# A change to a kernel

A Trainium2 kernel in raw Bass. Each change is traced through the code before it is run; then its result is given, and at the end why.

## The inputs

From the reference program:

~~~python
D_MODEL = 1024
BATCH = 1
SEQ = 512
DEPTH = 2
D_BRANCH = 512
M_HEADS = 4
M_HEAD_DIM = D_BRANCH // M_HEADS
M_CHUNK = 64
M_CONV = 4
R_BLOCKS = 8
R_BLOCK_DIM = D_BRANCH // R_BLOCKS
R_CONV = 4
R_C = 8.0
A_HEADS = 8
A_HEAD_DIM = D_BRANCH // A_HEADS
IDX_HEADS = 8
IDX_DIM = 64
TOPK_MAX = 256
Q_BLOCK = 128
ROPE_THETA = 10000.0
D_FF = 3 * D_MODEL
FFN_CONV = 3
EPS = 1e-6
IN_SPLITS = (
    2 * D_BRANCH,
    D_BRANCH,
    D_BRANCH,
    M_HEADS,
    M_HEADS,
    D_BRANCH,
    D_BRANCH,
    D_BRANCH,
    D_BRANCH,
    D_BRANCH,
    IDX_HEADS * IDX_DIM,
    IDX_DIM,
    IDX_HEADS,
    3 * D_MODEL,
)
N_IN = sum(IN_SPLITS)
CHUNK = 64
D_RWKV = D_MODEL // 2
HEAD_SIZE = 64
N_HEADS = D_RWKV // HEAD_SIZE
D_DECAY_LORA = max(32, int(round(1.8 * D_MODEL ** 0.5 / 32)) * 32)
D_AAA_LORA = max(32, int(round(1.8 * D_MODEL ** 0.5 / 32)) * 32)
D_MV_LORA = max(32, int(round(0.7 * D_MODEL ** 0.5 / 32)) * 32)
D_POOL = D_MODEL // 2
N_MOD = 6 * D_MODEL
def setup_inputs(seed=0):
    out = dict(first_inputs(seed))
    for name, value in second_inputs(seed + 1).items():
        if name != "x":
            out[name + "_2"] = value
    return out
def setup_inputs(seed=0):
    import zlib
    import numpy as np
    out = dict(_drawn_inputs(seed))
    spreads = {}
    factors = {'mlstm_conv_b': 5.5,
     'mlstm_i_bias': 64.0,
     'mlstm_norm': 5.305,
     'rglru_b_a': 44.713,
     'rglru_b_x': 23.775,
     'ffn_conv_b': 3.239,
     'norm_final': 2.729,
     'v_down_2': 2.987,
     'mu_v_2': 7.021,
     'w_up_2': 8.0,
     'a0_2': 8.0,
     'v0_2': 64.0,
     'v_up_2': 2.956,
     'k_k_2': 15.22,
     'k_a_2': 4.192,
     'lnx_g_2': 10.987,
     'lnx_b_2': 60.595,
     'pool_scale_2': 9.388,
     'norm_ffn': 4.118,
     'norm2_g_2': 3.491}
    for name, (base, spread) in spreads.items():
        noise = np.random.default_rng([zlib.crc32(name.encode()), seed]).standard_normal(out[name].shape)
        drawn = base * np.exp(spread * noise) if base else spread * noise
        out[name] = __import__('jax').numpy.asarray(drawn.astype(out[name].dtype))
    for name, factor in factors.items():
        out[name] = (out[name] * factor).astype(out[name].dtype)
    return out
~~~

## The kernel

This version passes the check below. Parts that the changes do not touch are left out, as marked.

~~~python
import math
from collections import namedtuple
from contextlib import ExitStack, contextmanager
import numpy as np
import concourse.bass as bass
from concourse import mybir
FP32 = mybir.dt.float32
FP32R = mybir.dt.float32r
ALU = mybir.AluOpType
ACT = mybir.ActivationFunctionType
AX = mybir.AxisListType
P = 128
D = 1024
S = 512
DEPTH = 2
KD = D // P
# ... lines 17 to 31 left out
CH = 64
NCH = S // CH
NP = 4
# ... lines 35 to 99 left out
ParamParts = namedtuple("ParamParts", "sp pe clear dve cols_ok")
# ... lines 101 to 106 left out
class Ring:
    def __init__(self, core):
        self.core = core
        self.raw = core.sb("w_raw", [P, 2, 2048])
        self.hi = core.sb("w_hi", [P, 2, 2048], FP32R)
        self.lo = core.sb("w_lo", [P, 2, 2048], FP32R)
# ... lines 113 to 133 left out
    def rest(self, dve, u, s, view):
        dve.wait_ge(self.rounded[s], u + 1)
        self.core.nc.vector.tensor_tensor(view(self.lo[:, s]), view(self.raw[:, s]),
                                          view(self.hi[:, s]).bitcast(FP32), ALU.subtract)\
# ... lines 138 to 142 left out
class Schedule:
# ... lines 144 to 167 left out
    def lo(self, dve, u, s):
        view = (lambda b: b)
        if isinstance(u, int):
            if u == self.end:
                return
            view = self.section(u).view[s]
        self.ring.rest(dve, u, s, view)
    def load(self, sp, names, more=True):
        at = [s.name for s in self.sections].index(names[0])
        secs = self.sections[at:at + len(names)]
        after = self.sections[at + len(names):at + len(names) + 1] if more else []
        for n, sec in enumerate(secs):
# ... lines 180 to 183 left out
            elif sec.pairs > 2:
# ... lines 185 to 193 left out
class Kernel:
# ... lines 195 to 204 left out
        self.core = core = Core(nc, ctx)
        self.ring = Ring(core)
        self.x = core.sb("x", [P, KD, S])
        self.hi = core.sb("act_hi", [P, KD, S], FP32R)
        self.lo = core.sb("act_lo", [P, KD, S], FP32R)
# ... lines 210 to 212 left out
        flat = core.sb("arena", [P, 52 * S + 16])
        self.arena = flat[:, 0:52 * S].rearrange("p (a n) -> p a n", n=S)
# ... lines 215 to 218 left out
        self.ps = ctx.enter_context(nc.psum_tensor("banks", [P, 8, S], FP32))
    def use(self, schedule):
        self.schedule = schedule
# ... lines 222 to 229 left out
    def col(self, name, j=0):
        buf, row, _ = self.param_at[name]
        return self.cols[:, buf, row + j:row + j + 1]
    def set_params(self, table):
        self.param_table, self.param_at, at = table, {}, [0, 0]
        for name, buf, views in table:
# ... lines 236 to 238 left out
    def params(self, bank=5):
        nc, core, ps = self.nc, self.core, self.ps
        zero, came, turned, cols_ok = (core.sem(self.tag + "rows_zero"), core.sem(self.tag + "param_in"),
                                       core.sem(self.tag + "param_t"), core.sem(self.tag + "cols_ok"))
# ... lines 243 to 258 left out
        def dve_part(dve):
            dve.wait_ge(turned, 1)
            nc.vector.tensor_copy(self.cols[:, :, :], ps[:, bank, 0:2 * P].rearrange("p (b n) -> p b n", b=2))\
                .then_inc(cols_ok, 1)
# ... lines 263 to 266 left out
        return ParamParts(sp_part, pe_part, clear_rows, dve_part, cols_ok)
# ... lines 268 to 271 left out
        ring, hi, lo = self.ring, self.hi, self.lo
# ... lines 273 to 294 left out
        ring, hi, lo = self.ring, self.hi, self.lo
# ... lines 296 to 303 left out
    def pe_token(self, pe, u):
        ring, hi, lo = self.ring, self.hi, self.lo
        for s in (0, 1):
# ... lines 307 to 309 left out
            for tt in range(ST):
                if s == 0:
                    pe.wait_ge(ring.bank_free[tt], u)
                rows = slice(tt * P, tt * P + P)
                out = self.ps[:, tt, s * SLOT:(s + 1) * SLOT]
# ... lines 315 to 317 left out
                if tt == 1:
                    last.then_inc(ring.tile[s], 1)
                if tt == ST - 1:
# ... lines 321 to 337 left out
    def six_dve(self, dve, n, j):
# ... lines 339 to 343 left out
        elif j in (1, 3):
# ... lines 345 to 361 left out
    def spread_pe(self, pe, n, rstd, bank, wait=True):
# ... lines 363 to 394 left out
    def normalise_dve(self, dve, n, gain, shift=None):
# ... lines 396 to 399 left out
        def lo_of(k):
            dve.wait_ge(n.hi, k + 1)
            hi = self.hi[:, k, :].bitcast(FP32)
            if shift is None:
                i = nc.vector.tensor_tensor(self.lo[:, k, :], tmp[k % 2], hi, ALU.subtract)
            else:
                i = nc.vector.scalar_tensor_tensor(self.lo[:, k, :], tmp[k % 2], shift(k), hi, ALU.add, ALU.subtract)
# ... lines 407 to 416 left out
        ring, nc, hi, lo = self.ring, self.nc, self.hi, self.lo
# ... lines 418 to 439 left out
        ring, nc, hi, lo = self.ring, self.nc, self.hi, self.lo
# ... lines 441 to 465 left out
    def pe_first_scaled(self, pe, u, n, order, between, spent):
        ring, nc, hi, lo = self.ring, self.nc, self.hi, self.lo
        for s in (0, 1):
# ... lines 469 to 471 left out
            for at, k in enumerate(order):
# ... lines 473 to 482 left out
                for t in (0, 1):
# ... lines 484 to 488 left out
                    elif s == 1 and t == 1:
# ... lines 490 to 493 left out
        ring, hi, lo = self.ring, self.hi, self.lo
# ... lines 495 to 511 left out
    def pe_second_plain(self, pe, u, order, spent):
        ring, hi, lo = self.ring, self.hi, self.lo
        for s in (0, 1):
# ... lines 515 to 520 left out
            for at, t in steps:
# ... lines 522 to 528 left out
                elif s == 1 and t == 1:
# ... lines 530 to 535 left out
    def merge(self, srcs, gate, acc_at, prod_at, out, first_bank=None, last_gates=None, conditions=None):
        nc, core, ring, ps, A = self.nc, self.core, self.ring, self.ps, self.arena
# ... lines 538 to 568 left out
        def pe_part(pe):
            for b in range(n_br):
# ... lines 571 to 574 left out
                for s in (0, 1):
# ... lines 576 to 578 left out
                    for t in range(4):
# ... lines 580 to 582 left out
                        elif first_made:
# ... lines 584 to 594 left out
        def dve_part(dve):
            def lo_of(b):
                dve.wait_ge(y_hi, b + 1 - first_made)
                hl = slice(4 * (b % 2), 4 * (b % 2) + 4)
                nc.vector.tensor_tensor(self.lo[:, hl, :], self.tiles(srcs[b], 4),
                                        self.hi[:, hl, :].bitcast(FP32), ALU.subtract).then_inc(y_lo, 1)
# ... lines 601 to 634 left out
class Outer:
# ... lines 636 to 657 left out
    def lo(self, dve, i, s):
        k = self.k
        dve.wait_ge(self.hi_ok, i * 2 + (s + 1))
        k.nc.vector.tensor_tensor(k.lo[:, self.at(i, s), :], self.source(i, s), k.hi[:, self.at(i, s), :].bitcast(FP32),
                                  ALU.subtract).then_inc(self.lo_ok, 1)
    def slot_pe(self, pe, i, s, first, left=None):
# ... lines 664 to 669 left out
        for kk in range(width):
            op = self.base + 2 * s + kk
            for m in (self.first_order if first and kk == 0 else range(KD)):
# ... lines 673 to 679 left out
                elif kk == width - 1 and m == KD - 1:
                    ins.then_inc(ring.done[s], 1)
                elif left is not None and kk == 0 and m == 1:
                    ins.then_inc(left, 1)
    def last_pe(self, pe, between):
# ... lines 685 to 689 left out
        for n, m in enumerate(self.order):
            cols = slice(m * P, m * P + P)
            for kk in (0, 1):
# ... lines 693 to 697 left out
                elif n == KD - 1 and kk == 1:
                    ins.then_inc(ring.done[s], 1)
                elif kk == 1:
# ... lines 701 to 732 left out
    def pe(self, pe, between):
        if not self.cut:
            self.early().pe(pe)
        if self.cut and self.stage:
            passed = self.k.core.sem("ring_passed")
            self.slot_pe(pe, self.pairs - 1, 0, False, passed)
            pe.wait_ge(passed, 5 * self.stage)
        else:
            self.slot_pe(pe, self.pairs - 1, 0, False)
        self.last_pe(pe, between)
# ... lines 743 to 808 left out
    def plain(self, gain, root_wide, conditions=None, places=range(KD)):
# ... lines 810 to 836 left out
        def dve_part(dve):
            def lo_of(i):
# ... lines 839 to 841 left out
                k.nc.vector.scalar_tensor_tensor(k.lo[:, at, :], k.x[:, m, :], gain(m), k.hi[:, at, :].bitcast(FP32),
                                                 ALU.mult, ALU.subtract).then_inc(n.lo, 1)
# ... lines 844 to 869 left out
    def scaled(self, gain, shift, root_wide, column_sums, column_at, shift_sums):
        k, n, last_u, last = self.k, self.n, self.u0 + self.pairs, self.pairs - 1
        nc, ps = k.nc, k.ps
# ... lines 873 to 901 left out
        def dve_part(dve):
            def lo_of(i):
                m = self.order[i]
                dve.wait_ge(n.hi, i + 1)
                nc.vector.scalar_tensor_tensor(k.lo[:, m, :], k.x[:, m, :], gain(m), k.hi[:, m, :].bitcast(FP32),
                                               ALU.mult, ALU.subtract).then_inc(n.lo, 1)
# ... lines 908 to 928 left out
    def norm_twice(self, nxt):
        k, n, last_u = self.k, self.n, self.u0 + self.pairs
        ps, nc = k.ps, k.nc
# ... lines 932 to 972 left out
        def final_x(dve):
            dve.wait_ge(n.spread, 2)
            for m in range(KD):
                g = nxt.col("first_gain", m)
# ... lines 977 to 981 left out
class First(Kernel):
# ... lines 983 to 1040 left out
    def token_half(self, pe, u, s, between={}):
# ... lines 1042 to 1044 left out
        for tt in range(ST):
            if s == 0:
                pe.wait_ge(ring.bank_free[tt], u)
            rows = slice(tt * P, tt * P + P)
            for k in range(KD):
                last = three_pass(self.nc, self.ps[:, tt, s * SLOT:(s + 1) * SLOT],
                                  (self.hi[:, k, rows], self.lo[:, k, rows]), (wh[:, k, :], wl[:, k, :]),
                                  k == 0, k == KD - 1)
            if tt == 1:
                last.then_inc(ring.tile[s], 1)
            if tt == ST - 1:
                last.then_inc(ring.done[s], 1)
            if tt in between:
                between[tt]()
# ... lines 1059 to 1070 left out
    def branch_inputs(self, n, rope_dram, small_dram, before, after=None, raw=None, late=None):
        nc, core, ring, ps, A = self.nc, self.core, self.ring, self.ps, self.arena
# ... lines 1073 to 1168 left out
        def spent_pe(pe):
# ... lines 1170 to 1174 left out
            for k in range(KD):
                for t in (0, 1):
# ... lines 1177 to 1181 left out
                    elif t == 1:
                        last.then_inc(spent, 1)
        def aw_pe(pe):
            pe.wait_ge(rows_ok, 2 if late else 1)
            for tt in range(ST):
                last = nc.tensor.transpose(ps[:, 6, 8 * tt:8 * tt + 8], aw_rows[:, tt * P:tt * P + P],
                                           self.c("ident")[64:72, 64:72])
            last.then_inc(aw_t, 1)
        def am_pe(pe):
            pe.wait_ge(am_rows, 1)
            for tt in range(ST):
                cols = slice(tt * P, tt * P + P)
                for i, r in ((0, R1), (4, R2)):
                    last = nc.tensor.transpose(ps[:, 6, tt * 8 + i:tt * 8 + i + 4], r[:, cols],
# ... lines 1196 to 1223 left out
        def value_pe(pe, h):
# ... lines 1225 to 1229 left out
            for tt in range(ST):
                for j in range(tt + 1):
                    lhs = prob[:, off[j] + (tt - j) * P:off[j] + (tt - j) * P + P]
                    last = nc.tensor.matmul(value_at[:, tt, 0:P + 1], lhs, self.values[:, j, h, :],
                                            start=(j == 0), stop=(j == tt))
# ... lines 1235 to 1245 left out
        def turn_pe(pe, h):
# ... lines 1247 to 1249 left out
            elif h == 3:
                pe.wait_ge(yt_used, 2)
            for tt in range(ST):
                last = nc.tensor.transpose(ps[:, turn_bank[h], tt * P:tt * P + P], num[:, h * ST + tt, :],
# ... lines 1254 to 1258 left out
        def late_turns_dve(dve):
            for h in (3, 2):
                dve.wait_ge(yt, h + 1)
                ts_(A[:, self.YA + h, :], ps[:, turn_bank[h], :], self.col("mlstm_norm", h), None, ALU.mult)\
# ... lines 1263 to 1356 left out
        def lru_gates_act(act, j):
# ... lines 1358 to 1362 left out
            for m, name in ((0, "lru_ba"), (1, "lru_bx")):
                for q in (0, 1):
                    r = slice(64 * q, 64 * q + 64)
                    ins = nc.scalar.activation(LT[m][r, :], ps[64 * m:64 * m + 64, 4 + q, :], ACT.Sigmoid,
                                               bias=self.col(name, j)[r, :])
# ... lines 1368 to 1387 left out
        def act_part(act):
# ... lines 1389 to 1495 left out
            for h in (0, 1):
# ... lines 1497 to 1501 left out
                nc.scalar.activation(A[:, self.YA + h, :], ps[:, turn_bank[h], :], ACT.Copy,
                                     scale=self.col("mlstm_norm", h)).then_inc(yt_used, 1)
# ... lines 1504 to 1506 left out
        tt_, ts_, stt_ = nc.vector.tensor_tensor, nc.vector.tensor_scalar, nc.vector.scalar_tensor_tensor
# ... lines 1508 to 1513 left out
        def forget_dve(dve):
# ... lines 1515 to 1526 left out
            stt_(R2, R0, -1.0, R0, ALU.mult, ALU.max).then_inc(neg_abs, 1)
        def running_dve(dve):
            dve.wait_ge(soft, 1)
            stt_(R0, R0, 0.0, R2, ALU.min, ALU.subtract)
# ... lines 1531 to 1533 left out
            tt_(R1, R1, R2, ALU.subtract)
# ... lines 1535 to 1545 left out
        def index_sum(dve, qt, hs):
            w = (qt + 1) * P
            total = A[:, self.SC + qt, 0:w]
            for h in hs:
# ... lines 1550 to 1554 left out
                else:
                    stt_(total, relu[c % 2][:, 0:w], g, total, ALU.mult, ALU.add).then_inc(relu_used, 1)
# ... lines 1557 to 1561 left out
        def conv_dve(dve, i, b, w, j, dst, taps, jw):
            dve.wait_ge(pad_ok, i)
            src = pad[b % 2]
            ts_(dst, src[:, 0:S], self.col(w + "_w", jw), self.col(w + "_b", j), ALU.mult, ALU.add)
            for t in range(1, taps):
                dve.drain()
                ins = stt_(dst, src[:, t:t + S], self.col(w + "_w", jw + t * self.conv_tiles[w]), dst,
                           ALU.mult, ALU.add)
            ins.then_inc(conv_ok, 1)
        def gap_dve(dve, h):
# ... lines 1572 to 1574 left out
            for j in range(ST):
                e = prob[:, off[j]:off[j] + S - j * P]
                ts_(e, ps[:, 7, j * P:S], am[:, j, h:h + 1], 0.0, ALU.subtract, ALU.max).then_inc(gap, 1)
        def prob_dve(dve, h):
            for j in range(ST):
# ... lines 1580 to 1585 left out
                stt_(e, score_at[j], SCALE, e, ALU.mult, ALU.mult).then_inc(p_ok, 1)
        def value_dve(dve, h):
# ... lines 1588 to 1596 left out
            stt_(head(rcp), head(den), -1.0, head(den), ALU.mult, ALU.max)
# ... lines 1598 to 1615 left out
        def lambda_dve(dve):
            lam = self.param("lambda")
            stt_(lru_c, lam, -1.0, lam, ALU.mult, ALU.max).then_inc(lam_neg, 1)
        def lru_constants(dve):
# ... lines 1620 to 1639 left out
            stt_(p2, p2, 2.0, p3, ALU.mult, ALU.add)
# ... lines 1641 to 1644 left out
        def lru_weight(dve, j):
# ... lines 1646 to 1653 left out
            stt_(t, y, 1.0, t, ALU.add, ALU.mult).then_inc(lru_w, 1)
# ... lines 1655 to 1664 left out
        def dve_part(dve):
# ... lines 1666 to 1679 left out
            if late:
# ... lines 1681 to 1690 left out
                for m in range(KD):
                    stt_(normed[m], self.x[:, m, :], late.gain(m), late.root_wide, ALU.mult, ALU.mult)\
# ... lines 1693 to 1695 left out
                for m in range(KD):
                    dve.wait_ge(n.hi, KD + m + 1)
                    tt_(self.lo[:, m, :], normed[m], self.hi[:, m, :].bitcast(FP32), ALU.subtract).then_inc(n.lo, 1)
# ... lines 1699 to 1807 left out
    def gates_attention(self):
        nc, core, ring, ps, A = self.nc, self.core, self.ring, self.ps, self.arena
# ... lines 1810 to 1825 left out
        def gate_steps(pe, first, count):
            for q in range(first, first + count):
# ... lines 1828 to 1838 left out
                elif i == 5 and b == 3 and k in (1, 3):
# ... lines 1840 to 1869 left out
        def att_pe(pe, n0):
            qt = order[n0]
            for h in range(A_HEADS):
# ... lines 1873 to 1878 left out
                elif n0:
# ... lines 1880 to 1892 left out
                elif n0:
# ... lines 1894 to 1971 left out
        def att_dve(dve, n0):
# ... lines 1973 to 2000 left out
            if n0 == 3:
                for s in (0, 1):
                    dve.wait_ge(half_hi, s + 1)
                    nc.vector.tensor_tensor(self.lo[:, 2 * s:2 * s + 2, :], self.tiles(self.YA + 2 * s, 2),
                                            self.hi[:, 2 * s:2 * s + 2, :].bitcast(FP32), ALU.subtract)\
# ... lines 2006 to 2028 left out
    def conditions(self, ada):
# ... lines 2030 to 2038 left out
        def add(dve, i):
# ... lines 2040 to 2042 left out
            elif i < 11:
# ... lines 2044 to 2055 left out
    def ffn_up(self, late, conditions, mod_at, params, down):
# ... lines 2057 to 2061 left out
        nc, core, ring, ps, A = self.nc, self.core, self.ring, self.ps, self.arena
# ... lines 2063 to 2071 left out
        def pe_part(pe):
            def between():
                params.pe(pe)
# ... lines 2075 to 2089 left out
        def gelu(act, i):
            for t in (0, 1):
# ... lines 2092 to 2095 left out
                elif isinstance(i, int) and i == LAST:
# ... lines 2097 to 2134 left out
        def dve_part(dve):
# ... lines 2136 to 2156 left out
            def lower(first, end):
                for at in range(first, end):
                    dve.wait_ge(n.hi, KD + at + 1)
                    nc.vector.tensor_tensor(self.lo[:, at, :], normed[at], self.hi[:, at, :].bitcast(FP32), ALU.subtract)\
# ... lines 2161 to 2217 left out
            params.dve(dve)
            self.schedule.lo(dve, u + LAST + 1, 1)
        def bank_ready(pe, m):
            if m < 4:
                pe.wait_ge(ring.bank_free[m], u + LAST + 1)
            elif m == 4:
                pe.wait_ge(mod_ok, 1)
            elif m == 5:
                pe.wait_ge(params.cols_ok, 1)
            elif m == 6:
# ... lines 2228 to 2230 left out
    def front(self, nxt, ada, mod_at):
        A = self.arena
        out = Outer(self, "o_", "w_out", 2, lambda i, s: self.tiles(8 + 4 * i + 2 * s, 2), base=4)
        def first_bank(pe, m):
            if m == 5:
                pe.wait_ge(self.core.sem("y_t_used"), 4)
            elif m == 6:
# ... lines 2238 to 2244 left out
        n1, late = out.plain(lambda k: self.col("norm_ffn", k), A[:, self.KI, :], conditions)
# ... lines 2246 to 2248 left out
        params = nxt.params()
        up = self.ffn_up(late, conditions, mod_at, params, self.down)
        early = self.down.early()
        def sp_part(sp):
            attention.sp(sp)
            self.load(sp, ["branch", "w_out"])
            params.sp(sp)
# ... lines 2256 to 2268 left out
        def dve_part(dve):
            attention.dve(dve)
            params.clear(dve)
# ... lines 2272 to 2277 left out
    def back_inputs(self, nxt, rope_scratch, small_dram):
        down = self.down
        down.settle()
        norm, late = down.plain(lambda k: nxt.col("norm_mix", k), self.arena[:, 24, :],
# ... lines 2282 to 2293 left out
class Second(Kernel):
# ... lines 2295 to 2369 left out
    def inputs(self, n, pool_w, lora_w, x_final, final_x=None):
        nc, core, ring, ps, A = self.nc, self.core, self.ring, self.ps, self.arena
# ... lines 2372 to 2390 left out
        def shift_dve(dve, n, b, mu, dst):
# ... lines 2392 to 2394 left out
            nc.vector.tensor_tensor(tmp[b % 2], before, z, ALU.subtract)
            dve.drain()
            nc.vector.scalar_tensor_tensor(dst, tmp[b % 2], mu, z, ALU.mult, ALU.add).then_inc(shift_ok, 1)
        def pool_out(act, g):
            act.wait_ge(pool_prod, g + 1)
            nc.scalar.activation(A[:, self.YB + g, :], ps[:, 4 + g, :], ACT.Copy,
                                 scale=self.col("pool_scale", g)).then_inc(pool_read, 1)
# ... lines 2402 to 2484 left out
        def pool_dve(dve, g):
# ... lines 2486 to 2498 left out
            nc.vector.tensor_tensor(out[:, 0:16], out[:, 0:16], pad[0][:, W:W + 16], ALU.subtract)
            nc.vector.scalar_tensor_tensor(out[:, 16:S], src[:, W + 16:W + S], 1.0 / 2 ** (g + 1),
                                           pad[0][:, W + 16:W + S], ALU.mult, ALU.subtract)
# ... lines 2502 to 2511 left out
        def dve_part(dve):
# ... lines 2513 to 2519 left out
            for b, name in enumerate(("mu_l0", "mu_l1", "mu_l2")):
                shift_dve(dve, b + 1, b, self.col(name), A[:, self.LORA + b, :])
# ... lines 2522 to 2534 left out
    def prepare(self, v_first):
        nc, core, ring, ps, A = self.nc, self.core, self.ring, self.ps, self.arena
# ... lines 2537 to 2573 left out
        def pe_part(pe):
# ... lines 2575 to 2605 left out
            for g in range(4):
                if g == 0:
                    pe.wait_ge(gg, 4)
                elif g == 1 and self.l:
                    pe.wait_ge(vv, 4)
                elif g == 2:
                    pe.wait_ge(root, 4)
                elif g == 3:
# ... lines 2614 to 2625 left out
        def act_part(act):
            for j in range(4):
# ... lines 2628 to 2630 left out
                nc.scalar.activation(T[0], ps[:, 4, :], ACT.Sigmoid, bias=self.col("w0", j)).then_inc(dec, 1)
                nc.scalar.activation(A[:, self.B + j, :], ps[:, 5, :], ACT.Sigmoid, bias=self.col("a0", j))\
                    .then_inc(aa, 1)
                if self.l:
                    act.wait_ge(lora_v, j + 1)
                    nc.scalar.activation(T[1], ps[:, 7, :], ACT.Sigmoid, bias=self.col("v0", j)).then_inc(vv, 1)
# ... lines 2637 to 2656 left out
        def dve_part(dve):
            ts_, tt_, stt_ = nc.vector.tensor_scalar, nc.vector.tensor_tensor, nc.vector.scalar_tensor_tensor
# ... lines 2659 to 2661 left out
            for j in range(4):
                r, kx, v, b, kk, g, vf = (A[:, x + j, :] for x in (self.R, self.K, self.V, self.B, self.KK,
                                                                   self.G, self.VF))
                ts_(kk, kx, self.col("k_k", j), None, ALU.mult)
# ... lines 2666 to 2671 left out
                if self.l:
                    tt_(X0, vf, v, ALU.subtract)
# ... lines 2674 to 2680 left out
                ts_(X0, b, 1.0, self.col("k_a", j), ALU.subtract, ALU.mult)
                dve.drain()
                stt_(kx, X0, 1.0, kx, ALU.add, ALU.mult)
                dve.drain()
                stt_(T[3], r, self.col("r_k", j), kx, ALU.mult, ALU.mult).then_inc(rk_ok, 1)
# ... lines 2686 to 2712 left out
    def turn_tokens(self, src, g, bank):
        for cc in (0, 1):
            for pr in range(NP):
                for h in (0, 1):
                    q = self.halves(h)
                    col = (cc * NP + pr) * CH
                    tok = (2 * g + cc) * CH
                    last = self.nc.tensor.matmul(self.ps[q, bank, col:col + CH], self.arena[q, src + pr, tok:tok + CH],
                                                 self.c("ident")[q, q], start=True, stop=True)
        return last
    def scan(self):
        nc, core, ps, A = self.nc, self.core, self.ps, self.arena
# ... lines 2725 to 2756 left out
        def pe_part(pe):
# ... lines 2758 to 2775 left out
            def output(g, cc, pr):
                tok = slice((2 * g + cc) * CH, (2 * g + cc) * CH + CH)
                for h in (0, 1):
                    q, col, o = self.halves(h), cols(cc, pr), quarter(pr)
                    nc.tensor.matmul(ps[q, Y_BANK, o], A[q, self.R + pr, tok], state[cc][q, o], start=True, stop=False)
                    nc.tensor.matmul(ps[q, Y_BANK, o], PKT[q, col], A[q, self.V_TM + g, col], start=False, stop=False)
                    last = nc.tensor.matmul(ps[q, Y_BANK, o], PBT[g % 2][q, col], U[q, o], start=False, stop=True)
                return last
            def right_side(g, cc, pr):
                tok = slice((2 * g + cc) * CH, (2 * g + cc) * CH + CH)
                for h in (0, 1):
                    q, col, o = self.halves(h), cols(cc, pr), quarter(pr)
                    nc.tensor.matmul(ps[q, S_BANK, o], A[q, self.KK + pr, tok], state[cc][q, o], start=True, stop=False)
                    last = nc.tensor.matmul(ps[q, S_BANK, o], AKT[q, col], A[q, self.V_TM + g, col],
# ... lines 2790 to 2800 left out
            def update(g, cc, pr):
                for h in (0, 1):
                    q, col = self.halves(h), cols(cc, pr)
                    nc.tensor.matmul(ps[q, S_BANK, quarter(pr)], A[q, self.KB_TM + g, col], A[q, self.V_TM + g, col],
                                     start=True, stop=False)
                    last = nc.tensor.matmul(ps[q, S_BANK, quarter(pr)], A[q, self.BB_TM + g, col],
# ... lines 2807 to 2847 left out
            for g in range(-1, 3):
# ... lines 2849 to 2854 left out
                for n in range(LAST + 1):
# ... lines 2856 to 2864 left out
                    elif n == 1:
# ... lines 2866 to 2869 left out
                    elif n == 2:
# ... lines 2871 to 2873 left out
                    elif n == 4:
# ... lines 2875 to 2885 left out
                    elif n == 0:
                        solve(g, 0)
                    elif n == 1:
# ... lines 2889 to 2894 left out
                    elif n == 2:
# ... lines 2896 to 2899 left out
                    elif n == 3:
# ... lines 2901 to 2977 left out
        def dve_part(dve):
            tt_, stt_ = nc.vector.tensor_tensor, nc.vector.scalar_tensor_tensor
# ... lines 2980 to 2983 left out
            def first_level(g):
# ... lines 2985 to 2989 left out
                tt_(both(first), four(self.c("ident2")), both(first), ALU.subtract)
# ... lines 2991 to 2999 left out
            def solution_mask(g):
                dve.wait_ge(a_ok, g + 1)
                for cc in (0, 1):
                    last = stt_(as3(half(PBT[g % 2], cc)), as3(ps[:, cc, 0:256]), -1.0,
# ... lines 3004 to 3019 left out
            def inverse_step(k, n, cc):
# ... lines 3021 to 3023 left out
                tt_(x, x, step, ALU.subtract).then_inc(x_ok, 1)
# ... lines 3025 to 3031 left out
            for g in range(-1, 3):
# ... lines 3033 to 3036 left out
                for n in range(LAST):
                    if g > 0 and n == 0:
                        output_mask(g)
                    elif g < 0 and n == 0:
                        key_mask(0)
                    elif g < 0 and n == 1:
                        output_mask(0)
                    elif g >= 0 and n == 1:
                        next_state(2 * g)
                    elif n == 3 and k < 3:
# ... lines 3047 to 3061 left out
                for cc in (0, 1):
                    dve.wait_ge(x_ps, 10 * k + 2 * LAST + cc + 1)
                    tt_(half(inverse, cc), XX[cc][:, 0:256], ps[:, w_bank[cc], 256:512], ALU.subtract).then_inc(final, 1)
# ... lines 3065 to 3069 left out
    def mixed(self):
        nc, core, ring, ps, A = self.nc, self.core, self.ring, self.ps, self.arena
# ... lines 3072 to 3085 left out
        def pe_part(pe):
# ... lines 3087 to 3089 left out
            for pr in range(NP):
                for c in range(NCH):
                    for h in (0, 1):
                        q = self.halves(h)
                        col = ((c % 2) * NP + pr) * CH
                        last = nc.tensor.matmul(ps[q, 4 + pr, c * CH:c * CH + CH],
                                                A[q, self.KB_TM + c // 2, col:col + CH],
# ... lines 3097 to 3101 left out
        def act_part(act):
# ... lines 3103 to 3117 left out
            for pr in range(NP):
                act.wait_ge(yt, pr + 1)
                nc.scalar.activation(A[:, self.R + pr, :], ps[:, 4 + pr, :], ACT.Identity,
                                     scale=self.col("lnx_g", pr), bias=self.col("lnx_b", pr)).then_inc(y_out, 1)
            act.wait_ge(sem("y_gated"), 1)
        def dve_part(dve):
# ... lines 3124 to 3139 left out
            for s in (0, 1):
                dve.wait_ge(half_hi, s + 1)
                nc.vector.tensor_tensor(self.lo[:, 2 * s:2 * s + 2, :], self.tiles(self.KK + 2 * s, 2),
                                        self.hi[:, 2 * s:2 * s + 2, :].bitcast(FP32), ALU.subtract).then_inc(half_lo, 1)
# ... lines 3144 to 3166 left out
    def gate_up(self, late, params, down):
        nc, core, ring, ps, A = self.nc, self.core, self.ring, self.ps, self.arena
# ... lines 3169 to 3177 left out
        def pe_part(pe):
# ... lines 3179 to 3182 left out
            self.pe_feature(pe, u + LAST, spent, (lambda: params.pe(pe)) if params else None)
# ... lines 3184 to 3210 left out
        def dve_part(dve):
            tt_, stt_ = nc.vector.tensor_tensor, nc.vector.scalar_tensor_tensor
            dve.sem_inc(used, 2)
            def normalised(at):
                m = order[at]
                stt_(normed[at], self.x[:, m, :], gain(m), root_wide, ALU.mult, ALU.mult).then_inc(n.normed, 1)
            def lower(at):
                dve.wait_ge(n.hi, KD + at + 1)
                stt_(self.lo[:, order[at], :], normed[at], shift(order[at]), self.hi[:, order[at], :].bitcast(FP32),
                     ALU.add, ALU.subtract).then_inc(n.lo, 1)
# ... lines 3221 to 3244 left out
            for t in (0, 1):
                dve.wait_ge(silu_ok, t + 1)
                stt_(A[:, self.HID + t, :], up[t], column(2 + t), g[t], ALU.add, ALU.mult).then_inc(used, 1)
# ... lines 3248 to 3253 left out
            if params:
                params.dve(dve)
# ... lines 3256 to 3260 left out
        def bank_ready(pe, m):
            if m < 4:
                pe.wait_ge(ring.bank_free[m], u + LAST + 1)
            elif m == 5 and params:
                pe.wait_ge(params.cols_ok, 1)
        down.bank_ready = bank_ready
        return Parts(None, pe_part, act_part, dve_part)
    def output(self, down, out):
        nc, core, ps, A = self.nc, self.core, self.ps, self.arena
# ... lines 3270 to 3317 left out
        def act_part(act):
            down.act(act)
            for m in range(KD):
# ... lines 3321 to 3324 left out
                nc.scalar.activation(self.x[:, m, :], self.x[:, m, :], ACT.Copy, scale=self.col("gain", m))\
# ... lines 3326 to 3359 left out
    def front(self, nxt, out_dram=None):
# ... lines 3361 to 3376 left out
        params = nxt.params() if nxt else None
        up = self.gate_up(late, params, self.down)
        after = self.down.early() if nxt else self.output(self.down, out_dram)
        def sp_part(sp):
# ... lines 3381 to 3389 left out
            if params:
                params.sp(sp)
# ... lines 3392 to 3406 left out
        def dve_part(dve):
            mixed.dve(dve)
            if params:
                params.clear(dve)
# ... lines 3411 to 3465 left out
def first_params(t, l):
    return [("norm_mix", 0, [tiled(t["norm_mix"][l])]),
# ... lines 3468 to 3478 left out
def second_params(t, l):
    mu = t["mu_shift_2"][l]
    params = [("ada_b", 0, [tiled(t["ada_b_2"][l])]), ("norm1", 0, [tiled(t["norm1_g_2"][l])]),
# ... lines 3482 to 3484 left out
    for name, key in (("w0", "w0_2"), ("a0", "a0_2"), ("k_k", "k_k_2"), ("k_a", "k_a_2"), ("lnx_g", "lnx_g_2"),
                      ("lnx_b", "lnx_b_2"), ("pool_scale", "pool_scale_2")):
        params.append((name, 0, [tiled(t[key][l])]))
    params.append(("v0", 0, [tiled(t["v0_2"][0])]))
    params.append(("r_k", 0, [t["r_k_2"][l].rearrange("(j h) n -> j (h n)", h=2)]))
    params.append(("norm2", 0, [tiled(t["norm2_g_2"][l])]))
    params.append(("gain", 0, [tiled(t["final_g_2"])]) if l else ("first_gain", 0, [tiled(t["norm_final"])]))
    return params
# ... lines 3493 to 3507 left out
        schedule = Schedule(f[0].ring, sections)
# ... lines 3509 to 3512 left out
        for k in g:
            k.kept_x, k.kept_pool = kept_x, kept_pool
        second_args = [dict(pool_w=t["pool_w_2"][l], v_first=v_first_scratch,
                            lora_w=(t["w_up_2"][l], t["a_up_2"][l], t["v_up_2"][0], t["g_up_2"][l]))
                       for l in range(DEPTH)]
        small = [(t["mlstm_i_bias"][l].rearrange("(h a) -> h a", a=1), t["mlstm_f_bias"][l].rearrange("(h a) -> h a", a=1),
                  t["rglru_w_a"][l], t["rglru_w_x"][l]) for l in range(DEPTH)]
        core = f[0].core
        mod_at = [f[0].small[:, 192 + 48 * l:240 + 48 * l] for l in range(DEPTH)]
        with nc.Block() as block:
            emit(core, block, opening(f[0], t["x"], t["positions"], t["c_2"], const_dram, rope_scratch, small[0]),
                 f[0].front(f[1], t["ada_w_2"][0], mod_at[0]))
            emit(core, block, f[0].back_inputs(f[1], rope_scratch, small[1]),
                 f[1].front(g[0], t["ada_w_2"][1], mod_at[1]))
            emit(core, block, f[1].back_scan(g[0], **second_args[0]), g[0].front(g[1]))
            emit(core, block, g[0].back_scan(g[1], **second_args[1]), g[1].front(None, out), last=True)
def tiled(v, p=P):
    return v.rearrange("(c p) -> c p", p=p)
def row(v):
    return v.rearrange("(a p) -> a p", a=1)
def opening(k, x_dram, pos_dram, c_dram, const_dram, rope_scratch, small_dram):
    nc, core, ps, A = k.nc, k.core, k.ps, k.arena
    ident_in, angles_in, const_in = core.sem("ident_in"), core.sem("angles_in"), core.sem("const_in")
    c_in = core.sem("c_in")
    x_in = [core.sem(f"x_in{t}") for t in range(ST)]
    ss_ok, mean_ok, root_ok, diag_ok, x_t = (core.sem("x_ss"), core.sem("x_mean"), core.sem("x_root"),
                                             core.sem("x_diag"), core.sem("x_t"))
    raw_t = core.sem("x_raw_t")
    ang, sin_ok, table_out = core.sem("angles"), core.sem("sines"), core.sem("table_out")
    table_ok, c_t, c_ok = core.sem("table_ok"), core.sem("condition_t"), core.sem("condition_ok")
    squares = A[:, 0:2, :].rearrange("p a n -> p (a n)")
    diag = A[:, 2, :].rearrange("p (t n) -> p t n", t=ST)
    xt = A[:, 28:36, :].rearrange("p (t k) n -> p t (k n)", t=ST)
    pos_i = A[:, 36, :].bitcast(mybir.dt.int32)
    a0, red, kq, cosr, over = (A[:, 37 + j, :] for j in range(5))
    table = A[:, 46:48, :]
    c_rows = A[0:8, 24, 0:P]
    rstd = k.small[:, 0:ST]
    bank_of = [1, 3, 0, 2, 4, 5, 6, 7]
    TWO_PI = 2 * math.pi
    C1 = 6.28125
    C2 = float(np.float32(np.round((TWO_PI - C1) * 2 ** 20) / 2 ** 20))
    C3 = float(np.float32(TWO_PI - C1 - C2))
    MAGIC = float(1.5 * 2 ** 23)
    PI_DOWN = float(np.nextafter(np.float32(math.pi), np.float32(0)))
    n = k.norm_sems("i_")
    params = k.params(1)
    u = k.u0["misc"]
    ident_end, freq_at = CONST_COLS["ident"][1], CONST_COLS["freq"][0]
    def keep_table(sp):
        sp.wait_ge(table_ok, 1)
        sp.dma_start(rope_scratch, table).then_inc(table_out, 16)
        sp.wait_ge(table_out, 16)
    def raw_pe(pe, tiles, banks):
        pe.wait_ge(const_in, 16)
        for m, b in zip(tiles, banks):
            for tt in range(ST):
                last = nc.tensor.transpose(ps[:, b, tt * P:tt * P + P], xt[:, tt, m * P:m * P + P], k.c("ident"))
            last.then_inc(raw_t, 1)
    def raw_act(act, tiles, banks):
        for m, b in zip(tiles, banks):
            act.wait_ge(raw_t, m + 1)
            nc.scalar.activation(k.x[:, m, :], ps[:, b, :], ACT.Copy).then_inc(n.x, 1)
    def raw_dve(dve, tiles, banks):
        for m, b in zip(tiles, banks):
            dve.wait_ge(raw_t, m + 1)
            nc.vector.tensor_copy(k.x[:, m, :], ps[:, b, :]).then_inc(n.x, 1)
    inputs = k.branch_inputs(n, rope_scratch, small_dram, None, keep_table, RawParts(raw_pe, raw_act, raw_dve))
    def sp_part(sp):
        def x_piece(t):
            sp.dma_start(xt[:, t, :], x_dram[0, t * P:t * P + P, :]).then_inc(x_in[t], 16)
        sp.dma_start(k.const[:, 0:ident_end], const_dram[:, 0:ident_end]).then_inc(ident_in, 16)
        sp.dma_start(k.const[:, freq_at:], const_dram[:, freq_at:]).then_inc(angles_in, 16)
        sp.dma_start(pos_i, pos_dram[0:1, :].broadcast_to([P, S])).then_inc(angles_in, 16)
        for t in range(ST):
            x_piece(t)
        k.schedule.load_pair(sp, k.schedule.sections[0], 0)
        sp.dma_start(k.const[:, ident_end:freq_at], const_dram[:, ident_end:freq_at]).then_inc(const_in, 16)
        inputs.sp(sp)
    def pe_part(pe):
# ... lines 3593 to 3605 stand in the diff
                    last.then_inc(x_t, 1)
        inputs.pe(pe)
    def act_part(act):
        def sum_of(t):
            act.wait_ge(x_in[t], 16)
            nc.scalar.activation(squares, xt[:, t, :], ACT.Square, accum_out=rstd[:, t:t + 1]).then_inc(ss_ok, 1)
        def root_of(t):
            act.wait_ge(mean_ok, t + 1)
            nc.scalar.activation(rstd[:, t:t + 1], rstd[:, t:t + 1], ACT.Sqrt).then_inc(root_ok, 1)
        act.dma_start(c_rows, tiled(c_dram[0])).then_inc(c_in, 16)
        params.sp(act)
        act.wait_ge(c_t, 1)
        nc.scalar.activation(k.small[:, 184:192], ps[:, 0, 0:8], ACT.Silu).then_inc(c_ok, 1)
        for t in range(ST):
            sum_of(t)
            act.drain()
# ... lines 3622 to 3634 stand in the diff
        def diagonal(t):
            r = rstd[:, t:t + 1]
            dve.wait_ge(ss_ok, t + 1)
            ts_(r, r, 1.0 / D, EPS, ALU.mult, ALU.add).then_inc(mean_ok, 1)
            dve.wait_ge(root_ok, t + 1)
            nc.vector.reciprocal(r, r)
            dve.drain()
            ts_(diag[:, t, :], k.c("ident"), r, None, ALU.mult).then_inc(diag_ok, 1)
        params.clear(dve)
        dve.wait_ge(angles_in, 32)
        nc.vector.tensor_copy(a0, pos_i)
        dve.drain()
        ts_(a0, a0, k.c("freq"), None, ALU.mult)
        dve.drain()
        ts_(kq, a0, 1.0 / TWO_PI, MAGIC, ALU.mult, ALU.add)
        dve.drain()
        ts_(kq, kq, MAGIC, None, ALU.subtract)
        dve.drain()
# ... lines 3653 to 3666 stand in the diff
        dve.drain()
        tt_(cosr, cosr, over, ALU.add)
        dve.drain()
# ... lines 3670 to 3681 stand in the diff
        inputs.dve(dve)
    return Parts(sp_part, pe_part, act_part, dve_part)
NAMES = ["x", "positions", "norm_mix", "w_in", "mlstm_conv_w", "mlstm_conv_b", "mlstm_i_bias", "mlstm_f_bias",
         "mlstm_norm", "rglru_conv_w", "rglru_conv_b", "rglru_w_a", "rglru_b_a", "rglru_w_x", "rglru_b_x",
         "rglru_lambda", "w_branch", "w_out", "norm_ffn", "ffn_up", "ffn_conv_w", "ffn_conv_b", "ffn_down",
         "norm_final", "c_2", "ada_w_2", "ada_b_2", "norm1_g_2", "w_in_2", "v_down_2", "mu_shift_2", "mu_v_2",
         "w0_2", "w_up_2", "a0_2", "a_up_2", "v0_2", "v_up_2", "g_up_2", "k_k_2", "k_a_2", "r_k_2", "lnx_g_2",
         "lnx_b_2", "pool_w_2", "pool_scale_2", "proj_a_2", "proj_b_2", "w_out_2", "norm2_g_2", "w_gu_2",
         "w_down_2", "final_g_2"]
def kernel(**inputs):
    import concourse.bacc as _bacc
    from concourse.bass_utils import run_bass_kernel_spmd as _run
    nc = _bacc.Bacc("TRN2", target_bir_lowering=False, num_devices=1)
    arrays, t = {}, {}
    for name in NAMES:
        a = np.ascontiguousarray(inputs[name])
        arrays[f"in_{name}"] = a
        t[name] = nc.dram_tensor(f"in_{name}", a.shape, mybir.dt.from_np(a.dtype), kind="ExternalInput").ap()
    arrays["in_constants"] = constants()
    const_dram = nc.dram_tensor("in_constants", arrays["in_constants"].shape, FP32, kind="ExternalInput").ap()
    out = nc.dram_tensor("out", (1, S, D), FP32, kind="ExternalOutput").ap()
    rope_scratch = nc.dram_tensor("rope_table", (P, 2, S), FP32, kind="Internal").ap()
    v_first_scratch = nc.dram_tensor("v_first", (P, 4, S), FP32, kind="Internal").ap()
    program(nc, t, const_dram, out, rope_scratch, v_first_scratch)
    r = _run(nc, [arrays], core_ids=[0])
    return r.results[0]["out"]
~~~

## The check

Each version is built for the chip and then run in the instruction-level simulator with its race detector on. The run must end, and the outputs must be finite and agree with the reference within bounds. A version can fail by a data race, a semaphore race, a deadlock, NaN or inf, wrong values, a read of memory that it has not written, or a refusal by the build. The simulator fills memory that was never written with NaN and refuses most reads of bytes that still belong to an earlier tile. The race detector takes semaphore waits and drains, with what follows from them, as order. Queue order serves between TensorE's matmuls and transposes, except in the row-tile case below; on another engine it does not order a compute instruction's write after an earlier compute instruction's read, whatever the distance. It also counts as data races, when nothing orders them, two engines on one PSUM bank and 32-partition quadrant, reads included; two matmuls from different row tiles of one tiling mode into one bank and quadrant; and two Pool instructions in which different Q7 cores both read or both write the same 16 partitions, the cores being counted from each operand's start partition. A wait on an engine's compute instruction covers its earlier compute instructions. Most reads of SBUF or PSUM bytes last written under another tensor's name are refused, padding included.

## Change 1, to the kernel above

~~~diff
--- before.py
+++ after.py
@@ -3593,13 +3593,15 @@
         pe.wait_ge(ident_in, 16)
         pe.wait_ge(c_in, 16)
         nc.tensor.transpose(ps[:, 0, 0:8], c_rows, k.c("ident")[0:8, 0:8]).then_inc(c_t, 1)
-        params.pe(pe)
-        pe.wait_ge(c_ok, 1)
-        pe.wait_ge(params.cols_ok, 1)
         for tt in range(ST):
             pe.wait_ge(x_in[tt], 16)
             pe.wait_ge(diag_ok, tt + 1)
-            for m in range(KD):
+            for m in (1, 3, 4, 5, 6, 7, 2, 0) if tt == 0 else range(KD):
+                if tt == 0 and m == 2:
+                    params.pe(pe)
+                    pe.wait_ge(c_ok, 1)
+                elif tt == 0 and m == 0:
+                    pe.wait_ge(params.cols_ok, 1)
                 last = nc.tensor.matmul(ps[:, bank_of[m], tt * P:tt * P + P], xt[:, tt, m * P:m * P + P],
                                         diag[:, tt, :], start=True, stop=True)
                 if tt == ST - 1:
@@ -3622,13 +3624,14 @@
             root_of(t)
         for s in (0, 1):
             k.schedule.hi(act, u, s)
-        act.wait_ge(ang, 1)
-        nc.scalar.activation(table[:, 0, :], cosr, ACT.Sin).then_inc(sin_ok, 1)
-        nc.scalar.activation(red, red, ACT.Sin).then_inc(sin_ok, 1)
         for m in range(KD):
             act.wait_ge(x_t, m + 1)
             nc.scalar.activation(k.hi[:, m, :], ps[:, bank_of[m], :], ACT.Copy, scale=k.col("norm_mix", m))\
                 .then_inc(n.hi, 1)
+        act.wait_ge(ang, 1)
+        nc.scalar.activation(table[:, 0, :], cosr, ACT.Sin).then_inc(sin_ok, 1)
+        nc.scalar.activation(red, red, ACT.Sin).then_inc(sin_ok, 1)
+        act.drain()
         inputs.act(act)
     def dve_part(dve):
         ts_, tt_, stt_ = nc.vector.tensor_scalar, nc.vector.tensor_tensor, nc.vector.scalar_tensor_tensor
@@ -3653,14 +3656,19 @@
         stt_(red, kq, -C1, a0, ALU.mult, ALU.add)
         dve.wait_ge(ident_in, 16)
         diagonal(0)
-        for c in (C2, C3):
-            dve.drain()
-            stt_(red, kq, -c, red, ALU.mult, ALU.add)
-        dve.drain()
         diagonal(1)
         params.dve(dve)
+        for c in (C2, C3):
+            dve.drain()
+            stt_(red, kq, -c, red, ALU.mult, ALU.add)
         diagonal(2)
         diagonal(3)
+        for s in (0, 1):
+            k.schedule.lo(dve, u, s)
+        for m in range(KD):
+            dve.wait_ge(n.hi, m + 1)
+            stt_(k.lo[:, m, :], ps[:, bank_of[m], :], k.col("norm_mix", m), k.hi[:, m, :].bitcast(FP32),
+                 ALU.mult, ALU.subtract).then_inc(n.lo, 1)
         ts_(cosr, red, math.pi / 2, None, ALU.add)
         dve.drain()
         ts_(over, cosr, math.pi, -TWO_PI, ALU.is_gt, ALU.mult)
@@ -3670,12 +3678,6 @@
         ts_(cosr, cosr, PI_DOWN, -PI_DOWN, ALU.min, ALU.max)
         ts_(red, red, PI_DOWN, -PI_DOWN, ALU.min, ALU.max)
         dve.drain().then_inc(ang, 1)
-        for s in (0, 1):
-            k.schedule.lo(dve, u, s)
-        for m in range(KD):
-            dve.wait_ge(n.hi, m + 1)
-            stt_(k.lo[:, m, :], ps[:, bank_of[m], :], k.col("norm_mix", m), k.hi[:, m, :].bitcast(FP32),
-                 ALU.mult, ALU.subtract).then_inc(n.lo, 1)
         dve.wait_ge(sin_ok, 2)
         ts_(table[:, 1, :], red, k.c("rope_sign"), None, ALU.mult).then_inc(table_ok, 1)
         dve.drain()
~~~

### Trace

1. The hunks, in order.
   - PE: `params.pe`, the `c_ok` wait and the `cols_ok` wait move inside the tt = 0 matmuls. Those now run m = 1,3,4,5,6,7,2,0. This touches PSUM banks 0 to 7 and `k.cols`.
   - ACT: the two Sin activations and the `ang` wait move after the eight `k.hi` writes. An `act.drain()` is added.
   - DVE: the C2/C3 steps on `red` move after `diagonal(1)` and `params.dve`, and one drain goes.
   - DVE: `schedule.lo` and the `k.lo` loop move ahead of the `cosr`/`over` work. The last hunk deletes their old place.

2. PE banks. `bank_of = [1, 3, 0, 2, 4, 5, 6, 7]`, so tt = 0 visits banks 3,2,4,5,6,7,0,1. Could a product land in bank 0 while ACT reads the condition transpose there? m = 2 is the bank 0 trip, and `pe.wait_ge(c_ok, 1)` stands before it; `c_ok` comes from the Silu that reads `ps[:, 0, 0:8]`. Bank 1 holds the parameter transposes (`k.params(1)`), read by the copy that increments `cols_ok`. m = 0 is the bank 1 trip and waits for `cols_ok` at 1. No PE write reaches either bank earlier, and tt = 1 to 3 follow both waits.

3. While DVE copies bank 1, PE may write bank 0. Different banks do not collide. Each product uses `start=True, stop=True`, and no sum is open when a later start clears bits of its bank. The Trainium skill's PSUM page says `first_mm` clears bits, not data, so earlier columns survive.

4. Does the PE move create a cycle? PE needs `x_in[0]` and `diag_ok` 1 before `params.pe`. DVE gives `diag_ok` 1 in `diagonal(0)`, which needs ACT's `ss_ok` 1 and `root_ok` 1. From PE, ACT needs only `c_t`, issued first there. `diagonal(1)` needs ACT again, not PE. Then `params.dve` waits for `turned`, which PE reaches after six products. `params.clear` is still first on DVE, so the row DMAs are not held. PE gets `cols_ok`, and tt = 1 finds `diag_ok` 2 set. `diagonal(2)` and `(3)` follow on DVE without PE.

5. The `red` chain. The C1 `stt_` writes `red`; `diagonal(0)` holds a `dve.drain()`, `diagonal(1)` another, and each trip of the C2/C3 loop starts with one. The C3 write is followed by the drains inside `diagonal(2)` and `diagonal(3)` before `ts_(cosr, red, ...)` reads it. The deleted drain guarded nothing in `diagonal(1)`, which touches `rstd[:, 1:2]` and `diag[:, 1]`.

6. Is `norm_mix` valid when ACT reads it as a scale? ACT waits `x_t` m+1, incremented at tt = 3 in order 0 to 7, after PE waited `cols_ok`. DVE wrote the columns itself in `params.dve`, and several drains precede the `k.lo` loop. That loop waits `n.hi` m+1, so on bank_of[m] DVE reads after ACT; at m = 0 ACT may be on bank 3 while DVE reads bank 1.

7. ACT against DVE. `schedule.lo` needs the rounding ACT finished before its `x_t` waits; the loop's last trip needs `n.hi` 8, which ACT now gives before `act.wait_ge(ang, 1)`. DVE then makes `cosr`, `over`, `red` and raises `ang` by a drain; ACT gives `sin_ok` 2; DVE writes `table[:, 1, :]` and `table_ok`. SP's `keep_table` waits on that. Its x pieces, constants and first pair of weights are issued before `inputs.sp`, so a blocked SP starves nothing in this chain.

8. Arena rows 37 to 41 stay in use past `n.lo` 8. Could something released by `n.lo` overwrite them? ACT enters `inputs.act` only after `ang` and its own drain; `inputs.dve` comes later on DVE. PE writes only PSUM. `table[:, 1, :] <- red` stood after the `n.lo` loop before as well, so only the `a0`, `kq`, `over` and `cosr` uses are new there. Other DMA writers inside `branch_inputs` are in left-out lines and cannot be checked.

9. Semaphore values: `ang` 1, `sin_ok` 2, `x_t` 8, `n.hi` 8, `n.lo` 8, with unchanged incrementers. The moved instructions keep their operands, so legality is unaltered, and no new allocation appears. The Sin arguments are still clamped by `PI_DOWN` before `ang`.

10. Nothing fails in the printed lines. The riskiest new access is the m = 0 product into bank 1 after the parameter copy, closed by `pe.wait_ge(params.cols_ok, 1)`. The remaining doubt is a hidden arena writer gated by `n.lo`. The version should pass.

Verdict before the run: it passes the check (chance of passing: 86 in 100).

### Result

The version passed the check.

## Why change 1 passed

A near version failed with a data race:

~~~text
RaceCondition: Single-core race (core 0)
WRITE(arena) without proper synchronization with prior op READ(arena) which is Activation instruction #33, but this WRITE is only synchronized with Activation instructions through #32.
Prior Instruction I-4190 : ACT Activation wait:S[angles]>=1 out=[dt.float32@arena_set+23552:[[26640, 128], [1, 512]]] in=[dt.float32@arena_set+20480:[[26640, 128], [1, 512]], 0, 1, 0] func=ActivationFunctionType.Sin  update:S[sines]++1
Current Instruction I-4202 : ACT Activation out=[dt.float32@arena_set+20480:[[26640, 4], [1, 512]]] in=[dt.float32@banks_set+1536:[[4096, 4], [1, 512]], 0, 1, 0] func=ActivationFunctionType.Copy 
~~~

From that version to this one:

~~~diff
--- before.py
+++ after.py
@@ -3632,4 +3632,5 @@
         nc.scalar.activation(table[:, 0, :], cosr, ACT.Sin).then_inc(sin_ok, 1)
         nc.scalar.activation(red, red, ACT.Sin).then_inc(sin_ok, 1)
+        act.drain()
         inputs.act(act)
     def dve_part(dve):
~~~

The weak place is ACT's hand-over to `inputs.act(act)`. Both `ACT.Sin` activations now follow the eight `.then_inc(n.hi, 1)` copies. A wait on an engine's compute instruction covers its earlier compute instructions, so a chain through `n.hi` used to cover both Sins and now stops before them.

The near version shows the effect. I-4190 is `activation(table[:, 0, :], cosr, ACT.Sin)`: 20480 is 40 × 512, `cosr`'s arena row, and 23552 is 46 × 512, the first row of `table`. I-4202 is an ACT Copy of four partitions from bank 3 (1536 = 3 × 512) into row 40. Its code is left out; it likely comes from `inputs.act`. The message calls it synchronized only through Activation #32, while I-4190 is #33. That #32 is the last `n.hi` copy, and that the chain runs through it, is likely.

The rule comes from the check: outside TensorE, queue order does not put a compute instruction's write after an earlier compute instruction's read, while drains count as order. `act.drain()` before `inputs.act(act)` is the only differing line, and it puts both Sins ahead of the write. The PE reordering is held by the `c_ok` wait before bank 0 and the `cols_ok` wait before bank 1.

On a chip. No chip run of this version is shown, and a pass in the simulator leaves that open.

The trace in hindsight. The forecast was right. Step 8 held the deciding point: "ACT enters `inputs.act` only after `ang` and its own drain". It did not link the drain to Sins that had lost their `n.hi` cover, and step 10 ranked the bank 1 product as riskiest instead.

Step 8 is false in "only the `a0`, `kq`, `over` and `cosr` uses are new there". `a0` is last read by the C1 `stt_` and `kq` by the C3 one, both before the `k.lo` loop. The in-place clamp and Sin of `red`, and the write of `table[:, 0, :]`, did move behind that loop.

Step 8's doubt about left-out writers gated by `n.lo` is settled for the simulator by the pass. Steps 4 and 7 lean on left-out lines: the bodies of `params.pe` and `params.sp`, `schedule.hi`, and where `inputs.sp` calls `keep_table`. The pass bears those readings out only in that the run ended without a deadlock or race.

To carry over. When ACT reads move behind the increments that later waits rely on, check which order still covers them before ACT reuses the same arena row. Outside TensorE, queue order does not cover a compute instruction's write after an earlier compute instruction's read; here a drain does.
